# A change to a kernel

A Trainium2 kernel in raw Bass for eight cores. Each change is traced through the code before it is run; then its result is given, and at the end why.

## The inputs

From the reference program:

~~~python
D_MODEL = 1024
BATCH = 1
SEQ = 1024
DEPTH = 2
GRID_W = 64
CTX_LEN = 256
CONV_WIDTH = 512
CONV_K = 3
N_HEADS = 8
N_KV_HEADS = 2
GROUP = N_HEADS // N_KV_HEADS
HEAD_DIM = 64
ATTN_WIDTH = N_HEADS * HEAD_DIM
KV_WIDTH = N_KV_HEADS * HEAD_DIM
WINDOW = 128
BLOCK = 128
ROPE_THETA = 10000.0
ROPE_FREQS = HEAD_DIM // 4
EPS = 1e-6
NEG = -1e30
IN_COLS = 4 * CONV_WIDTH + 2 * ATTN_WIDTH + 2 * KV_WIDTH + 2 * D_MODEL
kernel_name = "hybrid_conv_swa_dit_block"
_drawn_inputs = setup_inputs
def setup_inputs(seed: int = 0) -> dict:
    key = jax.random.key(seed)
    ks = jax.random.split(key, 14)
    nrm = jax.random.normal
    f32 = jnp.float32
    return {
        "x": nrm(ks[0], (BATCH, SEQ, D_MODEL), f32),
        "c": nrm(ks[1], (BATCH, D_MODEL), f32),
        "ctx": nrm(ks[2], (BATCH, CTX_LEN, D_MODEL), f32),
        "c_ctx": nrm(ks[3], (D_MODEL,), f32),
        "norm_w": 1.0 + 0.02 * nrm(ks[4], (DEPTH, D_MODEL), f32),
        "w_mod": nrm(ks[5], (DEPTH, D_MODEL, 3 * D_MODEL), f32) * (0.5 * D_MODEL ** -0.5),
        "b_mod": 0.01 * nrm(ks[6], (DEPTH, 3 * D_MODEL), f32),
        "w_in": nrm(ks[7], (DEPTH, D_MODEL, IN_COLS), f32) * D_MODEL ** -0.5,
        "conv_w": nrm(ks[8], (DEPTH, CONV_K, CONV_WIDTH), f32) * CONV_K ** -0.5,
        "w_a_out": nrm(ks[9], (DEPTH, CONV_WIDTH, D_MODEL), f32) * CONV_WIDTH ** -0.5,
        "w_b_out": nrm(ks[10], (DEPTH, ATTN_WIDTH, D_MODEL), f32) * ATTN_WIDTH ** -0.5,
        "attn_sink": 0.5 * nrm(ks[11], (DEPTH, N_HEADS), f32),
        "w_o": nrm(ks[12], (DEPTH, D_MODEL, D_MODEL), f32) * D_MODEL ** -0.5,
        "final_norm_w": 1.0 + 0.02 * nrm(ks[13], (D_MODEL,), f32),
    }
def setup_inputs(seed=0):
    import zlib
    import numpy as np
    out = dict(_drawn_inputs(seed))
    spreads = {}
    factors = {'ctx': 5.613, 'norm_w': 7.302, 'b_mod': 6.476, 'attn_sink': 8.0, 'final_norm_w': 2.742}
    for name, (base, spread) in spreads.items():
        noise = np.random.default_rng([zlib.crc32(name.encode()), seed]).standard_normal(out[name].shape)
        drawn = base * np.exp(spread * noise) if base else spread * noise
        out[name] = __import__('jax').numpy.asarray(drawn.astype(out[name].dtype))
    for name, factor in factors.items():
        out[name] = (out[name] * factor).astype(out[name].dtype)
    return out
~~~

## The kernel

This version passes the check below. Parts that the changes do not touch are left out, as marked.

~~~python
import concourse.bass as bass
import numpy as np
from concourse import mybir
from contextlib import ExitStack
F32 = mybir.dt.float32
F32R = mybir.dt.float32r
BF16 = mybir.dt.bfloat16
ACT = mybir.ActivationFunctionType
ALU = mybir.AluOpType
AX = mybir.AxisListType
CORES = 8
D, SEQ, CTX, DEPTH, GRID_W = 1024, 1024, 256, 2, 64
CONV, CONV_K, HEADS, KV_HEADS, HD = 512, 3, 8, 2, 64
ATT, BLK, EPS, NEG = HEADS * HD, 128, 1e-6, -1e30
SCALE = HD ** -0.5
P = 128
KT = D // P
CT = CONV // P
PAIRS = HEADS // 2
BANK = 512
# ... lines 21 to 27 left out
WIN = 5 * BLK
LAT = 3 * BLK
MAIN = LAT + 2
OUTER = WIN - MAIN
HALF = OUTER // 2
STORE = MAIN + CTX
MIX = LAT + CTX
KEYS = WIN + CTX
CTX_BLK = WIN // BLK
OWN = 2 * BLK - HALF
V_C = 0
V_NW = V_C + 2 * KT
V_BM = V_NW + DEPTH * KT
V_CW = V_BM + DEPTH * 3 * KT
V_FN = V_CW + DEPTH * CONV_K * CT
# ... lines 43 to 45 left out
V_ALL = V_SEL + 2
RAW = 4
WS = 3
MORE = 2 * WS
BANKS = 4
EARLY = 2
XCHUNKS = 4
XK = KT // XCHUNKS
GROUPS, ROWS = 4, 32
CHUNK = KEYS // GROUPS
MID = 5
# ... lines 57 to 63 stand in the diff
        self.kind, self.layer, self.i, self.split = kind, layer, i, split
        self.parts = []
        self.raw = self.u = self.begins = self.ends = self.mod = None
    def ws(self):
        return self.u if self.u <= WS else (self.u - 1) % WS
# ... lines 69 to 72 left out
class Pair:
    def __init__(self, n, layer, tiles):
        self.n, self.layer, self.tiles = n, layer, tiles
        self.rows_after = self.sum_after = 0
    def early(self):
# ... lines 78 to 80 left out
        self.n, self.layer, self.pair, self.block = n, layer, pair, block
        lat = block < CTX_BLK
        self.keys = ([block - 1, block, block + 1] if lat else []) + [CTX_BLK, CTX_BLK + 1]
# ... lines 84 to 89 left out
        self.part = Part(2 * BLK)
class Plan:
    def __init__(self):
        self.items, self.tiles, self.pairs, self.steps = [], [], [], []
# ... lines 94 to 96 left out
    def new_tile(self, kind, layer, i, split=False):
# ... lines 98 to 106 left out
        if kind in "vk":
# ... lines 108 to 110 left out
        elif kind in ("wa", "wb"):
# ... lines 112 to 115 left out
        elif kind in ("wo", "wc"):
            spans = [(LAT, "h", 1, 0)] if kind == "wo" else [(CTX, "h", MAIN, LAT)]
        elif kind in ("C", "U"):
# ... lines 119 to 128 left out
    def build(self):
        it = self.items
        due = []
        for layer in range(DEPTH):
# ... lines 133 to 144 left out
            def fill(n):
                while n > 0 and (begun or todo):
                    if not begun:
                        kind, i = todo.pop(0)
                        begun.extend(self.tile(kind, layer, i))
                    slot = begun.pop(0)
                    if slot[1].kind == "Z" and not begun:
                        convolve()
                    it.append(slot)
                    if slot[1].kind == "U" and not begun:
                        conv.append(slot[1])
                    n -= 1 if slot[1].kind != "wa" or layer else 0.5
# ... lines 157 to 159 left out
            def modulate(n=1):
                for _ in range(n):
                    if not rows and firsts:
                        at, i = firsts.pop(0)
# ... lines 164 to 174 left out
            def queries(pair):
                slots = self.tile("q", layer, pair)
                return slots, [("stack", slots[0][1], n) for n in range(len(slots))]
            if layer == 0:
                k, v = self.tile("k", 0, 0), self.tile("v", 0, 0)
                slots, stacks = queries(0)
                keys = k[0][1]
                early = [self.pair(0, j, KT + j) for j in range(KT)]
                def rows_at(j):
                    return [("row", early[j], 0), ("row", early[j], 1)] if j < KT else []
                def summed(j):
                    return [("modsum", early[j]), ("modk", j), ("norm0", j)] if j < KT else []
# ... lines 187 to 205 stand in the diff
                v, k = self.tile("v", 1, 0), self.tile("k", 1, 0)
                qs = [queries(pair) for pair in range(3)]
                it += [wc[0], ("stat", 1, 0), wc[1], wc[2], ("rstd", 1, 0)]
                while due:
                    it.append(("modsum", due.pop(0)))
# ... lines 211 to 220 left out
                keys = k[0][1]
# ... lines 222 to 226 left out
            for pair in range(PAIRS):
                for block in blocks:
                    st = self.step(layer, pair, block)
                    it.append(("scores", st))
                    stacks = []
                    if layer and pair + 1 < PAIRS:
                        stacks = qs[pair + 1][1]
                    if layer == 0 and block == blocks[-1] and pair + 1 < PAIRS:
                        fill(len(begun))
                        slots, stacks = queries(pair + 1)
# ... lines 237 to 253 left out
            for i in range(KT // 2):
                for kind, j in (("gb", 2 * i), ("gb", 2 * i + 1)):
                    it += self.tile(kind, layer, j)
# ... lines 257 to 265 left out
            for j in range(KT):
                it += self.tile("wo", layer, j)
                if layer == 0:
                    modulate()
            if layer == 0:
# ... lines 271 to 277 stand in the diff
        for n, item in enumerate(self.items):
            if item[0] == "row":
                t = item[1].tiles[item[2]]
                t.mod, self.mods = self.mods, self.mods + 1
                t.begins = t.ends = n
# ... lines 283 to 291 left out
            if item[0] in ("slot", "av"):
# ... lines 293 to 299 left out
                else:
                    part.s, part.bank, part.turn = slots, ring % BANKS, ring // BANKS
                    slots, ring = slots + 1, ring + 1
            if item[0] == "slot":
                t, part = item[1], item[1].parts[item[2]]
                if t.kind in "kq" and (part.src == "o" or part.col != MAIN):
                    part.rope, ropes = ropes, ropes + 1
                if t.kind in ("Z", "zb"):
                    part.tanh, tanhs = tanhs, tanhs + 1
                    if item[2] == 0:
                        self.th_tiles.append(t)
# ... lines 311 to 329 stand in the diff
            self.low_after.setdefault(low, []).append(t)
            self.split_after.setdefault(after, []).append(t)
            t.begins = after
        self.tiles.sort(key=lambda t: t.begins)
        for n, t in enumerate(self.tiles):
            t.raw = n
        self.tables_after = max(t.raw for pair in self.pairs if pair.early() for t in pair.tiles)
        early = {t.raw for pair in self.pairs if pair.early() for t in pair.tiles}
        last_split = [[t for t in self.split if t.ws() == w][-1] for w in range(WS)]
# ... lines 339 to 354 stand in the diff
            if RAW <= t.slot < RAW + MORE and not before:
                self.raw_before[t.raw] = last_split[(t.slot - RAW) // 2]
# ... lines 357 to 362 stand in the diff
    def find(self, kind, layer, i):
        return next(t for t in self.tiles if (t.kind, t.layer, t.i) == (kind, layer, i))
def norm_parts(layer):
    if layer == 0:
        return [("x", 0, MAIN, 0), ("x", MAIN, CTX, MAIN), ("o", 0, OUTER, STORE)]
# ... lines 368 to 374 left out
def build(nc, plan, xs_in, xo_in, vec_in, cos_in, sin_in, mask_in, wt, out):
    stack = ExitStack()
    with stack:
        def sb(name, shape, dt=F32):
            return stack.enter_context(nc.sbuf_tensor(name, shape, dt))
# ... lines 380 to 387 left out
        ident, ident_b, ones = sb("ident", [P, P]), sb("ident_b", [P, P], BF16), sb("ones", [P, P])
        mask = sb("mask", [P, 6, BLK], BF16)
        cos_s, sin_s = sb("cos_s", [P, WIN]), sb("sin_s", [P, WIN])
        eps = sb("eps", [P, 1])
        vec = sb("vec", [P, V_ALL])
# ... lines 393 to 399 stand in the diff
        z0 = zone([("more", [P, MORE, KT * P], F32)], [("ws", [P, WS, 2, KT * P], F32R)])
        more, ws = z0["more"], z0["ws"]
        hS = sb("hS", [P, 2, KT, STORE], F32R)
        z6 = zone([("mid", [P, MID, KT * P], F32)],
                  [("kS", [P, 2, KV_HEADS, KEYS], F32R), ("v_all", [P, KEYS // BLK, KV_HEADS, P], F32R)])
        mid, kS, v_all = z6["mid"], z6["kS"], z6["v_all"]
        z5 = zone([("early", [P, EARLY, KT * P], F32)], [("szb", [P, PAIRS, MIX], F32)])
        early, szb = z5["early"], z5["szb"]
# ... lines 408 to 425 left out
        yS, xs, yf, h_own, x_own = (z1[n] for n in ("yS", "xs", "yf", "h_own", "x_own"))
        xo, vraw, k_raw, k_shuf, k_out, m = (z2[n] for n in ("xo", "vraw", "k_raw", "k_shuf", "k_out", "m"))
# ... lines 428 to 431 left out
        pp = stack.enter_context(nc.psum_tensor("pp", [P, BANKS, BANK], F32))
        pS = stack.enter_context(nc.psum_tensor("pS", [P, 3 * BANK], F32))
        pM = stack.enter_context(nc.psum_tensor("pM", [P, BANK], F32))
        def sem(name):
# ... lines 436 to 444 stand in the diff
        mm_done = sem("mm_done")
        slot_read = sems("slot_read", BANKS + 2)
# ... lines 447 to 454 stand in the diff
            sem(n) for n in ("rope_cos", "rope_shuf", "rope_sin", "rope_out", "st_hi", "st_lo"))
        v_turned, v_hi, v_lo = sem("v_turned"), sem("v_hi"), sem("v_lo")
        scores_done, mx_ready, negm_ready, sinkin_ready, exp_done, den_ready, rden_ready, p_ready = (
            sem(n) for n in ("scores_done", "mx_ready", "negm_ready", "sinkin_ready", "exp_done",
                             "den_ready", "rden_ready", "p_ready"))
        turn_done, pt_hi, pt_lo, half_ready, att_done = (
            sem(n) for n in ("turn_done", "pt_hi", "pt_lo", "half_ready", "att_done"))
        tanh_done, pads_zero, conv_step, y_hi, y_lo = (
            sem(n) for n in ("tanh_done", "pads_zero", "conv_step", "y_hi", "y_lo"))
        m_done, m_hi, x1_got, x_kept, xw_ready, out_ready, out_sent = (
            sem(n) for n in ("m_done", "m_hi", "x1_got", "x_kept", "xw_ready", "out_ready", "out_sent"))
# ... lines 466 to 470 left out
        def wait_summed(eng, part):
            eng.wait_ge(mm_done, part.s + 1)
# ... lines 473 to 480 left out
        def conv_cols(part, n):
            if n:
                return slice(part.pos, part.pos + part.w)
            at = part.pos and MAIN
# ... lines 485 to 499 left out
        def m_before(layer, d, n):
            return 2 * d + n if layer == 0 else 2 * KT + d
# ... lines 502 to 508 stand in the diff
            return 3 * k + part if layer == 0 else 3 * KT + part * KT + k
        def h_of(part):
            return hO if part.src == "o" else hS
        def squares(k):
# ... lines 513 to 520 stand in the diff
        def stat_before(layer):
            return sum(STATS[n] for n in range(layer))
        def raw_tile(t):
            if t.slot < RAW:
                return raw[:, t.slot]
# ... lines 526 to 537 left out
        def wait_split(eng, t):
            eng.wait_ge(w_lo[t.ws()], t.ws_turn())
# ... lines 540 to 553 left out
        x_av = {layer: [st for st in plan.steps if st.layer == layer][-1].part for layer in range(DEPTH)}
# ... lines 555 to 559 left out
        def rope_cols(t, part):
            at = MAIN if part.src == "o" else part.col
            return slice(at, at + part.w)
        def rope_places(t, part):
            if t.kind == "k":
                at = part.pos - CTX if part.src == "o" else part.pos
                places = [(k_raw, part.pos), (k_shuf, at), (k_out, at)]
            else:
                places = [(tensor, part.pos) for tensor in (q_raw, q_shuf, q_out)]
            if part.rope is None:
                places = places[:1]
            return [tensor[:, at:at + part.w] for tensor, at in places]
# ... lines 572 to 584 left out
        def runs(blocks):
            out_ = []
            for n, b in enumerate(blocks):
                if out_ and out_[-1][1] + out_[-1][2] == b:
                    out_[-1][2] += 1
                else:
                    out_.append([n, b, 1])
            return out_
        @block.sync
        def _(sp):
            def load(t):
# ... lines 596 to 605 stand in the diff
                k = slice(n * XK, (n + 1) * XK)
                sp.dma_start(xs[:, k], xs_in[:, k]).then_inc(x_got[n], 16)
                sp.dma_start(xo[:, k], xo_in[:, k]).then_inc(x_got[n], 16)
            for t in plan.tiles:
                load(t)
                if t.raw == plan.tables_after:
                    sp.dma_start(cos_s[:], cos_in).then_inc(tab_got, 16)
                    sp.dma_start(sin_s[:], sin_in).then_inc(tab_got, 16)
                    sp.dma_start(mask_f[:], mask_in).then_inc(tab_got, 16)
            for h in range(2):
                sp.wait_ge(out_ready, h + 1)
                k = slice(h * KT // 2, (h + 1) * KT // 2)
                sp.dma_start(out[:, k], h_own[:, k, 0:BLK]).then_inc(out_sent, 16)
            sp.wait_ge(out_sent, 32)
        @block.gpsimd
        def _(pool):
            for t, value in ((silu_p, 0.0), (ident, 0.0), (ident_b, 0.0), (ones, 1.0), (eps, EPS)):
                pool.memset(t[:], value).then_inc(const_ready, 1)
            pool.wait_ge(const_ready, 3)
            for mat in (ident, ident_b):
                pool.affine_select(out=mat[:], in_=mat[:], compare_op=ALU.not_equal, fill=1.0,
                                   base=0, pattern=[[-1, P]], channel_multiplier=1)\
                    .then_inc(const_ready, 1)
        @block.scalar
        def _(act):
            def split_after(n):
                for t in plan.split_after.get(n, []):
                    if t.ws_before() is not None:
                        wait_used(act, plan.split[t.ws_before()])
                    wait_raw(act, t)
# ... lines 636 to 642 stand in the diff
                wait_roped(t, part)
                if t.layer:
                    act.wait_ge(scores_done, steps_before(1, 0))
                    for before in plan.mid_last[:4]:
                        wait_raw_free(act, before)
                else:
                    wait_used(act, plan.split[WS])
# ... lines 650 to 664 left out
            def take_raw(t, part):
                wait_summed(act, part)
                if t.kind == "q" and q_before(t):
                    act.wait_ge(st_lo, q_before(t).parts[-1].stack + 1)
# ... lines 669 to 672 left out
            act.wait_ge(vec_got, 16)
            act.activation(silu_t[:], vec[:, V_C:V_C + 2 * KT], ACT.Tanh, scale=0.5).then_inc(silu_tanh, 1)
            act.preload_act_table(ACT.Sqrt)
            for at, item in enumerate(plan.items):
# ... lines 677 to 682 stand in the diff
                    act.activation(to[:, 0:STORE], xs[:, k, :], ACT.Square).then_inc(sq_ready, 1)
                    act.activation(to[:, STORE:KEYS], xo[:, k, :], ACT.Square).then_inc(sq_ready, 1)
                elif kind == "stat":
                    layer, n = item[1:]
                    a, w = stat_parts(1)[n] if layer else (0, CHUNK)
                    act.wait_ge(const_ready, 7)
                    act.wait_ge(sum_done, stat_before(layer) + n + 1)
                    act.activation(acc[:, a:a + w] if layer else grouped(), pS[:, n * BANK:n * BANK + w], ACT.Sqrt,
                                   bias=eps[:, 0:1], scale=1.0 / D).then_inc(rms_ready, 1)
                elif kind == "spread":
                    for h in range(2):
                        act.wait_ge(spread_done, h + 1)
                        act.activation(acc[:, 2 * h * CHUNK:2 * (h + 1) * CHUNK].rearrange("p (g t) -> p g t", g=2),
                                       pp[:, 2 * h:2 * h + 2, 0:CHUNK], ACT.Copy, scale=1.0 / ROWS)\
                            .then_inc(acc_ready, 1)
                elif kind == "table":
                    act.preload_act_table(ACT.Exp)
                elif kind == "own":
                    for k in range(KT):
                        act.wait_ge(own_t, k + 1)
                        act.activation(h_own[:, k, :], h_own[:, k, :], ACT.Identity,
                                       bias=modv[:, 1, k, 0:1]).then_inc(own_ready, 1)
                elif kind == "row":
                    pair, e = item[1:]
                    if e:
# ... lines 708 to 716 stand in the diff
                        act.wait_ge(xn_ready, norm_before(0, part, k) + 1)
                        act.activation((hS if name == "x" else hO)[:, 0, k, col:col + w], hf[:, part, 0:w],
# ... lines 719 to 725 stand in the diff
                        act.activation(x_own[:], x1[:, :, OWN:OWN + BLK], ACT.Copy).then_inc(x_kept, 1)
                    _, col, w, _ = norm_parts(layer)[part]
                    s = 1 if col == MAIN else 0
                    for k in range(k0, k1):
# ... lines 730 to 733 left out
                        act.activation(hS[:, 0, k, col:col + w], h, ACT.Identity, bias=shift)\
                            .then_inc(hh_ready, 1)
# ... lines 736 to 814 left out
                elif kind == "scores":
# ... lines 816 to 820 left out
                    for h in range(2):
                        act.activation(prob[:, h, 0:st.W], pS[:, h * st.W:(h + 1) * st.W], ACT.Exp,
                                       bias=negm[:, b, h:h + 1], scale=SCALE,
# ... lines 824 to 852 left out
                elif kind == "final":
                    act.wait_ge(sum_done, stat_before(2) + 1)
                    act.activation(acc[:, 0:BLK], pS[:, 0:BLK], ACT.Sqrt, bias=eps[:, 0:1], scale=1.0 / D)\
                        .then_inc(rms_ready, 1)
                split_after(at)
        @block.vector
        def _(dve):
            def rope(t, part):
                before, shuf, after = rope_places(t, part)
                dve.wait_ge(tab_got, 48)
                wait_read(dve, part)
                dve.tensor_tensor(after, before, cos_s[:, rope_cols(t, part)], ALU.mult).then_inc(rope_cos, 1)
# ... lines 865 to 877 stand in the diff
                    for a, b, n in key_cols(t, part):
                        for g in range(KV_HEADS):
                            own = slice(g * HD, (g + 1) * HD)
# ... lines 881 to 893 left out
            def low(t):
# ... lines 895 to 907 left out
            def lowered(layer, part, k, h):
                name, col, w, _ = norm_parts(layer)[part]
                s = 1 if col == MAIN else 0
                to = hS if name == "x" else hO
# ... lines 912 to 916 left out
            def convolve(t):
# ... lines 918 to 932 left out
                elif layer or i:
                    split = ya_before(CT if layer else i)
                    dve.wait_ge(y_lo, split)
                    dve.wait_ge(y_hi, split)
                w = BLK if layer else STORE
                for tap in range(CONV_K):
                    at = V_CW + (layer * CONV_K + tap) * CT + i
# ... lines 940 to 942 left out
                    else:
                        dve.scalar_tensor_tensor(out=cv[:, 0:w], in0=cu[:, tap:tap + w],
                                                 scalar=vec[:, at:at + 1], in1=cv[:, 0:w],
                                                 op0=ALU.mult, op1=ALU.add).then_inc(conv_step, 1)
                    dve.wait_ge(conv_step, conv_at(layer, i, tap + 2))
# ... lines 948 to 953 stand in the diff
                                     in0=silu_t[:].rearrange("p (s k) -> p s k", s=2), scalar=1.0,
                                     in1=vec[:, V_C:V_C + 2 * KT].rearrange("p (s k) -> p s k", s=2),
                                     op0=ALU.add, op1=ALU.mult).then_inc(silu_ready, 1)
# ... lines 957 to 978 stand in the diff
                            dve.wait_ge(hl_ready, norm_before(0, part, k - 1) + 1)
                        scaled(0, part, k, hf[:, part])
                        if k == part == 0:
                            low(plan.split[0])
                    lowered(0, 0, k, hf[:, 0])
                    if k:
                        dve.wait_ge(hl_ready, norm_before(0, 2, k - 1) + 1)
# ... lines 986 to 988 left out
                    if k == KT - 1:
                        dve.wait_ge(hl_ready, 3 * KT)
# ... lines 991 to 996 left out
                elif kind == "modv":
                    layer, t0, t1 = item[1:]
                    first = layer * 3 * KT + t0
# ... lines 1000 to 1007 left out
                    last.then_inc(modv_ready, 1)
                    dve.wait_ge(modv_ready, group)
                    if layer:
# ... lines 1011 to 1015 left out
                        last.then_inc(moda_ready, 1)
                    if item[3] == 3 * KT:
                        g = modv[:, layer, 2 * KT:3 * KT, 0:1 if layer else 2]
                        dve.tensor_scalar(g, g, 0.25, None, ALU.mult).then_inc(modg_ready, 1)
                elif kind == "rstd":
                    layer, n = item[1:]
# ... lines 1022 to 1028 stand in the diff
                        dve.scalar_tensor_tensor(out=h_own[:, k, :], in0=x1[:, k, c],
                                                 scalar=mod_a[:, 1, k, 0:1], in1=acc[:, c],
# ... lines 1031 to 1037 stand in the diff
                        if part * KT + k >= 4:
                            dve.wait_ge(hl_ready, n - 3)
                        scaled(layer, part, k, hf1[:, n % 4])
# ... lines 1041 to 1043 left out
                elif kind == "slot":
# ... lines 1045 to 1057 left out
                    elif t.kind in ("Z", "zb"):
# ... lines 1059 to 1063 left out
                        to = th[:, c] if t.kind == "Z" else szb[:, t.i, mix(part)]
# ... lines 1065 to 1072 left out
                    elif t.kind == "B":
# ... lines 1074 to 1076 left out
                        to = yf[:, t.i, :] if layer else cv[:, c]
# ... lines 1078 to 1200 left out
        def _(pe):
# ... lines 1202 to 1224 left out
            def project(t, n):
# ... lines 1226 to 1235 left out
                for k in range(kts):
# ... lines 1237 to 1239 left out
                    if t.split:
                        a = {"h": hS, "o": hO, "y": yS}[part.src]
                        hi, lo = halves(t, 0)[:, at:at + P], halves(t, 1)[:, at:at + P]
# ... lines 1243 to 1265 left out
            for item in plan.items:
# ... lines 1267 to 1280 left out
                elif kind == "modsum":
                    pair = item[1]
                    pe.wait_ge(rows_kept, pair.n + 1)
                    wait(pe, modv_ready, pair.sum_after)
                    for e, t in enumerate(pair.tiles):
                        at = 2 * (t.layer * 3 * KT + t.i)
                        last = pe.matmul(pM[:, at:at + 2], rows_s[:, e * P:(e + 1) * P], vec[:, V_SEL:V_SEL + 2],
                                         start=True, stop=True)
                    last.then_inc(mod_done, 1)
# ... lines 1290 to 1296 stand in the diff
                elif kind == "spread":
                    pe.wait_ge(rstd_ready, 1)
                    for g in range(GROUPS):
                        rows = slice(g * ROWS, (g + 1) * ROWS)
                        last = pe.matmul(pp[:, g, 0:CHUNK], ones[rows, :], grouped()[rows, :], start=True, stop=True)
                        if g % 2:
                            last.then_inc(spread_done, 1)
                elif kind == "first":
                    kind, k = item[1:]
# ... lines 1306 to 1320 stand in the diff
                    layer, n = item[1:]
                    a, w = stat_parts(layer)[n]
                    pe.wait_ge(sq_added, added_before(0, KT, n))
                    pe.wait_ge(pt_lo, next(st for st in plan.steps if st.layer == layer).rounds0)
                    pe.matmul(pS[:, n * BANK:n * BANK + w], ones[:], acc[:, a:a + w],
                              start=True, stop=True).then_inc(sum_done, 1)
# ... lines 1327 to 1329 left out
                elif kind == "vturn":
# ... lines 1331 to 1335 left out
                    for r in range(V_ROUNDS[layer]):
                        for n, b in enumerate(blocks[4 * r:4 * r + 4]):
                            at = r * BANK + n * BLK
# ... lines 1339 to 1361 left out
                elif kind == "turn":
                    st = item[1]
                    pe.wait_ge(p_ready, 2 * st.n + 2)
                    for r in range(st.rounds):
                        for t in range(2 * r, min(2 * r + 2, len(st.keys))):
                            for h in range(2):
                                at = (2 * t + h) * BLK
# ... lines 1369 to 1420 left out
    plan = Plan()
# ... lines 1422 to 1428 left out
        kind, layer, i = t.kind, t.layer, t.i
        if kind in ("wa", "wb"):
# ... lines 1431 to 1441 left out
    for core in range(CORES):
        win = padded[core * BLK:core * BLK + WIN]
        main = np.concatenate([win[HALF:HALF + MAIN], ctx[0]])
        outer = np.concatenate([win[:HALF], win[HALF + MAIN:]])
        cos_t, sin_t = rope_tables(core)
        vec = np.concatenate([channels(a) for a in (c, c_ctx, norm_w, b_mod, conv_w, final_norm_w)]
                             + [np.broadcast_to(attn_sink.reshape(1, -1), (P, DEPTH * HEADS)), edges(core), row_places()],
                             axis=1)
# ... lines 1450 to 1456 left out
~~~

## The check

Each version is built for the chip and then run in the instruction-level simulator with its race detector on. The run must end, and the outputs must be finite and agree with the reference within bounds. A version can fail by a data race, a semaphore race, a deadlock, NaN or inf, wrong values, a read of memory that it has not written, or a refusal by the build. The simulator fills memory that was never written with NaN and refuses most reads of bytes that still belong to an earlier tile.

## Change 1, to the kernel above

~~~diff
--- before.py
+++ after.py
@@ -57,7 +57,7 @@
 class Part:
     def __init__(self, w, src=None, col=None, pos=None):
         self.w, self.src, self.col, self.pos = w, src, col, pos
-        self.rope = self.rotated = self.stack = None
+        self.rope = self.stack = None
         self.off, self.frees, self.turn = 0, True, 0
 class Tile:
     def __init__(self, kind, layer, i, split):
@@ -187,19 +187,20 @@
                 def first(kind, j):
                     return [("first", kind, j)]
                 it += [("square", j) for j in range(KT)]
-                it += [("stat", 0, 0), ("rstd", 0, 0), ("spread",)]
-                it += rows_at(0) + summed(0) + first("k", 0) + rows_at(1) + summed(1)
-                it += first("v", 0) + first("k", 1) + first("v", 1) + first("q", 0) + rows_at(2) + first("q", 1)
-                it += summed(2) + rows_at(3)
-                for j in range(2, KT):
-                    it += first("k", j) + summed(j + 1) + rows_at(j + 2) + first("v", j) + first("q", j)
-                it += [("table",)] + k + v + slots
+                it += [("stat", 0, 0), ("rstd", 0, 0), ("table",)] + rows_at(0) + [("spread",)] + summed(0) + rows_at(1)
+                it += first("k", 0) + summed(1) + first("v", 0) + rows_at(2) + first("k", 1) + summed(2)
+                it += first("v", 1) + rows_at(3) + first("k", 2) + summed(3) + first("v", 2) + first("q", 0)
+                it += rows_at(4) + first("q", 1) + summed(4) + first("k", 3) + first("q", 2) + first("v", 3)
+                it += rows_at(5) + first("q", 3)
+                for j in range(4, KT):
+                    it += summed(j + 1) + first("k", j) + first("v", j) + rows_at(j + 2) + first("q", j)
+                it += k + slots + v + [("stack", keys, 0)]
                 fill(1)
+                it.append(("stack", keys, 1))
+                fill(1)
+                it += [("stack", keys, 2), ("vturn", 0)] + stacks
+                fill(3)
                 modulate()
-                it.append(("vturn", 0))
-                fill(1)
-                it += stacks + [("stack", keys, n) for n in range(3)]
-                fill(3)
                 blocks, n_fill = [1, 2, 3, CTX_BLK, CTX_BLK + 1], (2, 1)
             else:
                 wc = [self.tile("wc", 0, j)[0] for j in range(KT)]
@@ -271,7 +272,7 @@
                 modulate(2 * len(firsts) + len(rows))
         it.append(("final",))
     def number(self):
-        slots = ring = ropes = rotated = stacks = splits = tanhs = 0
+        slots = ring = ropes = stacks = splits = tanhs = 0
         self.mods_before = {}
         self.th_tiles = []
         self.raw_before = {}
@@ -311,19 +312,24 @@
             if item[0] == "stack":
                 part = item[1].parts[item[2]]
                 part.stack, stacks = stacks, stacks + 1
-                if part.rope is not None:
-                    part.rotated, rotated = rotated, rotated + 1
         self.split = [t for t in self.tiles if t.split]
         for t in self.split:
             t.u, splits = splits, splits + 1
         self.split_after, self.low_after = {}, {}
-        at = {item[0:1] + (item[1].n,) if item[0] == "modsum" else item: n for n, item in enumerate(self.items)
-              if item[0] in ("modsum", "modk", "norm0")}
-        opening = [(at["modsum", 0], None), (at["modsum", 1], at["modk", 1]), (at["norm0", 1], at["norm0", 1]),
-                   (at["norm0", 5], at["norm0", 5])]
+        at = {}
+        for n, item in enumerate(self.items):
+            if item[0] == "modsum":
+                at["modsum", item[1].n] = n
+            elif item[0] in ("modk", "norm0"):
+                at[item] = n
+            elif item[0] == "stack" and item[1].layer == 0 and item[1].i == 0:
+                at["stack", item[1].kind, item[2]] = n
+        placed = [(at["modk", 0], None), (at["norm0", 0], at["norm0", 0]), (at["norm0", 2], at["norm0", 2]),
+                  (at["norm0", 6], at["norm0", 6]), (at["stack", "k", 0], at["stack", "k", 0]),
+                  (at["stack", "k", 2], at["stack", "k", 2]), (at["stack", "q", 1], at["stack", "q", 1])]
         for t in self.split:
-            if t.u <= WS:
-                after, low = opening[t.u]
+            if t.u < len(placed):
+                after, low = placed[t.u]
             else:
                 after = self.split[t.ws_before()].ends
                 low = next(n for n in range(after + 1, len(self.items)) if self.items[n][0] in ("slot", "norm"))
@@ -339,16 +345,21 @@
         attended = max(n for n, item in enumerate(self.items) if item[0] == "av" and item[1].layer == 0)
         keyed = next(n for n, item in enumerate(self.items)
                      if item[0] == "vturn" and item[1] or item[0] == "stack" and (item[1].kind, item[1].layer) == ("k", 1))
+        self.attended = attended
         users = [[] for _ in range(RAW + MORE + EARLY + MID)]
-        free = [-1] * RAW + [last_split[n // 2].ends for n in range(MORE)] + [-1] * EARLY + [attended] * MID
+        free = [-1] * RAW + [last_split[n // 2].ends for n in range(MORE)] + [-1] * (EARLY + MID)
         for t in self.tiles:
             def allowed(slot):
                 if RAW <= slot < RAW + MORE:
                     return last_split[(slot - RAW) // 2].raw < t.raw
                 if slot >= RAW + MORE + EARLY:
-                    return t.begins > attended and t.ends < keyed
+                    soon = t.begins < self.split[WS].begins or slot >= RAW + MORE + EARLY + 2
+                    return t.raw in early and soon or t.begins > attended and t.ends < keyed
                 return slot < RAW or t.raw in early
-            t.slot = min(filter(allowed, range(RAW + MORE + EARLY + MID)), key=lambda slot: free[slot])
+            def order(slot):
+                late = slot >= RAW + MORE + EARLY and t.raw not in early
+                return max(free[slot], attended) if late else free[slot], slot if t.raw not in early else -slot
+            t.slot = min(filter(allowed, range(RAW + MORE + EARLY + MID)), key=order)
             free[t.slot] = t.begins if t.split else t.ends
             before = users[t.slot]
             self.raw_before[t.raw] = before[-1] if before else None
@@ -357,6 +368,8 @@
             t.raw_use = len(before)
             before.append(t)
         self.mid_last = [users[n][-1] for n in range(RAW + MORE + EARLY, RAW + MORE + EARLY + MID)]
+    def after_attention(self, t, before):
+        return t.begins > self.attended and (before is None or before.begins < self.attended)
     def last(self, kind, layer, i=None):
         return [t for t in self.tiles if t.kind == kind and t.layer == layer
                 and i in (None, t.i)][-1].parts[-1]
@@ -393,7 +406,7 @@
         silu_t, silu_p = sb("silu_t", [P, 2 * KT]), sb("silu_p", [P, KT, ROWS])
         rows_s = sb("rows_s", [P, 2 * P])
         modv, mod_a = sb("modv", [P, DEPTH, 3 * KT, 2]), sb("mod_a", [P, DEPTH, KT, 2])
-        nsink = sb("nsink", [P, DEPTH * HEADS])
+        nsink, nw_b = sb("nsink", [P, DEPTH * HEADS]), sb("nw_b", [P, 2, KT])
         mx, negm, sinkin, sinkexp, rsum, rden = (
             sb(n, [P, 2, 2]) for n in ("mx", "negm", "sinkin", "sinkexp", "rsum", "rden"))
         raw = sb("raw", [P, RAW, KT * P])
@@ -436,9 +449,9 @@
             return stack.enter_context(nc.semaphore(name))
         def sems(name, n):
             return [sem(f"{name}{i}") for i in range(n)]
-        const_ready, vec_got, tab_got, silu_tanh, silu_ready, mask_ready, nsink_ready = (
+        const_ready, vec_got, tab_got, silu_tanh, silu_ready, mask_ready, nsink_ready, half_bias = (
             sem(n) for n in ("const_ready", "vec_got", "tab_got", "silu_tanh", "silu_ready",
-                             "mask_ready", "nsink_ready"))
+                             "mask_ready", "nsink_ready", "half_bias"))
         x_got = sems("x_got", XCHUNKS)
         raw_got = sems("raw_got", RAW + MORE + EARLY + MID)
         w_hi, w_lo = sem("w_hi"), sems("w_lo", WS + 1)
@@ -447,8 +460,8 @@
         row_done, rows_kept, mod_done, modv_ready, moda_ready, modg_ready, own_t, own_ready = (
             sem(n) for n in ("row_done", "rows_kept", "mod_done", "modv_ready", "moda_ready", "modg_ready",
                              "own_t", "own_ready"))
-        sq_ready, sq_used, sq_added, sum_done, rms_ready, rstd_ready, spread_done, acc_ready = (
-            sem(n) for n in ("sq_ready", "sq_used", "sq_added", "sum_done", "rms_ready", "rstd_ready",
+        sq_ready, sqv_ready, sq_used, sq_added, sum_done, rms_ready, rstd_ready, spread_done, acc_ready = (
+            sem(n) for n in ("sq_ready", "sqv_ready", "sq_used", "sq_added", "sum_done", "rms_ready", "rstd_ready",
                              "spread_done", "acc_ready"))
         xn_ready, hh_ready, hl_ready = (sem(n) for n in ("xn_ready", "hh_ready", "hl_ready"))
         rope_cos, rope_shuf, rope_sin, rope_out, st_hi, st_lo = (
@@ -502,7 +515,7 @@
         def sq_before(layer, j, n):
             if layer < 0:
                 return 2 * j + n
-            return 2 * KT + (2 * layer + n) * KT + j
+            return 2 * KT - 2 + (2 * layer + n) * KT + j
         def added_before(layer, j, n):
             return (KT - 1) * (2 * layer + n) + max(j - 1, 0)
         def norm_before(layer, part, k):
@@ -513,8 +526,6 @@
             return acc if k % 3 == 2 else sq[:, k % 3]
         def grouped():
             return sq[:, 1, CHUNK:2 * CHUNK]
-        def moda_count(layer, k):
-            return k + 1 if layer == 0 else KT + 1
         def rows_of(pair):
             return pS[:, 2 * BANK:2 * BANK + 2 * P] if pair.early() else pM[:, P:3 * P]
         STATS = {0: 1, 1: 2, 2: 1}
@@ -596,10 +607,10 @@
                 before = plan.raw_before[t.raw]
                 if RAW <= t.slot < RAW + MORE and before:
                     wait_used(sp, before)
+                elif t.slot >= RAW + MORE + EARLY and plan.after_attention(t, before):
+                    wait_summed(sp, x_av[0])
                 elif before:
                     wait_raw_free(sp, before)
-                elif t.slot >= RAW + MORE + EARLY:
-                    wait_summed(sp, x_av[0])
                 sp.dma_start(raw_tile(t), wt[t.raw]).then_inc(raw_got[t.slot], 16)
             sp.dma_start(vec[:], vec_in).then_inc(vec_got, 16)
             for n in range(XCHUNKS):
@@ -636,7 +647,7 @@
                     act.activation(halves(t, 0), raw_tile(t), ACT.Copy).then_inc(w_hi, 1)
             def wait_roped(t, part):
                 if part.rope is not None:
-                    act.wait_ge(rope_out, part.rotated + 1)
+                    act.wait_ge(rope_out, part.rope + 1)
                 else:
                     wait_read(act, part)
             def stack_k(t, part):
@@ -677,6 +688,8 @@
                 kind = item[0]
                 if kind == "square":
                     k = item[1]
+                    if k == KT - 1:
+                        continue
                     act.wait_ge(x_got[k // XK], 32)
                     to = squares(k)
                     wait(act, sq_used, k - 2)
@@ -708,9 +721,17 @@
                         act.wait_ge(row_done, pair.tiles[1].mod + 1)
                         wait(act, mod_done, pair.n)
                         act.activation(rows_s[:], rows_of(pair), ACT.Copy).then_inc(rows_kept, 1)
+                elif kind == "modk":
+                    k = item[1]
+                    act.wait_ge(mod_done, plan.mods_before[item])
+                    act.wait_ge(half_bias, 2)
+                    act.activation(modv[:, 0, k, :], pM[:, 2 * k:2 * k + 2], ACT.Identity,
+                                   bias=vec[:, V_BM + k:V_BM + k + 1], scale=0.5)
+                    act.activation(mod_a[:, 0, k, :], pM[:, 2 * (KT + k):2 * (KT + k) + 2], ACT.Identity,
+                                   bias=nw_b[:, 1, k:k + 1], scale=nw_b[:, 0, k:k + 1]).then_inc(modv_ready, 1)
                 elif kind == "norm0":
                     k = item[1]
-                    act.wait_ge(moda_ready, moda_count(0, k))
+                    act.wait_ge(modv_ready, k + 1)
                     for part in range(3):
                         name, col, w, _ = norm_parts(0)[part]
                         s = 1 if col == MAIN else 0
@@ -719,7 +740,7 @@
                                        ACT.Identity, bias=modv[:, 0, k, s:s + 1]).then_inc(hh_ready, 1)
                 elif kind == "norm":
                     layer, part, k0, k1 = item[1:]
-                    act.wait_ge(moda_ready, moda_count(layer, 0))
+                    act.wait_ge(moda_ready, 1)
                     if layer:
                         wait_summed(act, plan.last("wc" if part else "wo", 0))
                     if (layer, part) == (1, 1):
@@ -865,13 +886,12 @@
                 dve.stream_shuffle(shuf, before, list(range(16, 32)) + list(range(16))).then_inc(rope_shuf, 1)
                 dve.wait_ge(rope_shuf, part.rope + 1)
                 dve.tensor_tensor(shuf, shuf, sin_s[:, rope_cols(t, part)], ALU.mult).then_inc(rope_sin, 1)
+                dve.wait_ge(rope_cos, part.rope + 1)
+                dve.wait_ge(rope_sin, part.rope + 1)
+                dve.tensor_tensor(after, after, shuf, ALU.add).then_inc(rope_out, 1)
             def stack_low(t, part):
                 if part.rope is not None:
-                    _, shuf, after = rope_places(t, part)
-                    dve.wait_ge(rope_cos, part.rope + 1)
-                    dve.wait_ge(rope_sin, part.rope + 1)
-                    dve.tensor_tensor(after, after, shuf, ALU.add).then_inc(rope_out, 1)
-                    dve.wait_ge(rope_out, part.rotated + 1)
+                    dve.wait_ge(rope_out, part.rope + 1)
                 dve.wait_ge(st_hi, part.stack + 1)
                 r = roped(t, part)
                 if t.kind == "k":
@@ -948,6 +968,9 @@
             dve.wait_ge(vec_got, 16)
             dve.tensor_scalar(nsink[:], vec[:, V_SINK:V_SINK + DEPTH * HEADS], -1.0, None, ALU.mult)\
                 .then_inc(nsink_ready, 1)
+            dve.tensor_scalar(nw_b[:, 0, :], vec[:, V_NW:V_NW + KT], 0.5, None, ALU.mult).then_inc(half_bias, 1)
+            dve.scalar_tensor_tensor(out=nw_b[:, 1, :], in0=vec[:, V_BM + KT:V_BM + 2 * KT], scalar=1.0,
+                                     in1=vec[:, V_NW:V_NW + KT], op0=ALU.add, op1=ALU.mult).then_inc(half_bias, 1)
             dve.wait_ge(silu_tanh, 1)
             dve.wait_ge(const_ready, 1)
             dve.scalar_tensor_tensor(out=silu_p[:, :, 0:2].rearrange("p k s -> p s k"),
@@ -957,22 +980,16 @@
             dve.wait_ge(silu_ready, 1)
             for at, item in enumerate(plan.items):
                 kind = item[0]
-                if kind == "modk":
+                if kind == "square" and item[1] == KT - 1:
                     k = item[1]
-                    dve.wait_ge(mod_done, plan.mods_before[item])
-                    for t in (k, KT + k):
-                        last = dve.scalar_tensor_tensor(
-                            out=modv[:, 0, t, :], in0=pM[:, 2 * t:2 * t + 2], scalar=0.5,
-                            in1=vec[:, V_BM + t:V_BM + t + 1].broadcast_to([P, 2]), op0=ALU.mult, op1=ALU.add)
-                    last.then_inc(modv_ready, 1)
-                    dve.wait_ge(modv_ready, k + 1)
-                    dve.scalar_tensor_tensor(
-                        out=mod_a[:, 0, k, :], in0=modv[:, 0, KT + k, :], scalar=1.0,
-                        in1=vec[:, V_NW + k:V_NW + k + 1].broadcast_to([P, 2]), op0=ALU.add, op1=ALU.mult)\
-                        .then_inc(moda_ready, 1)
+                    dve.wait_ge(x_got[k // XK], 32)
+                    to = squares(k)
+                    dve.wait_ge(sq_used, k - 2)
+                    dve.tensor_tensor(to[:, 0:STORE], xs[:, k, :], xs[:, k, :], ALU.mult).then_inc(sqv_ready, 1)
+                    dve.tensor_tensor(to[:, STORE:KEYS], xo[:, k, :], xo[:, k, :], ALU.mult).then_inc(sqv_ready, 1)
                 elif kind == "norm0":
                     k = item[1]
-                    dve.wait_ge(moda_ready, moda_count(0, k))
+                    dve.wait_ge(modv_ready, k + 1)
                     for part in range(2):
                         dve.wait_ge(acc_ready, part + 1)
                         if k:
@@ -1022,7 +1039,7 @@
                     a, w = stat_parts(1)[n]
                     reciprocal(layer, n, acc[:, a:a + w] if layer else grouped())
                 elif kind == "own":
-                    dve.wait_ge(moda_ready, moda_count(1, 0))
+                    dve.wait_ge(moda_ready, 1)
                     dve.wait_ge(rstd_ready, stat_before(1) + 1)
                     c = slice(OWN - 1, OWN + BLK + 1)
                     for k in range(KT):
@@ -1031,7 +1048,7 @@
                                                  op0=ALU.mult, op1=ALU.mult).then_inc(own_t, 1)
                 elif kind == "norm":
                     layer, part, k0, k1 = item[1:]
-                    dve.wait_ge(moda_ready, moda_count(layer, 0))
+                    dve.wait_ge(moda_ready, 1)
                     dve.wait_ge(rstd_ready, stat_before(layer) + part + 1)
                     for k in range(k0, k1):
                         n = norm_before(layer, part, k)
@@ -1290,7 +1307,11 @@
                 elif kind == "square":
                     k = item[1]
                     for g in range(GROUPS):
-                        pe.wait_ge(sq_ready, sq_before(-1, k, int((g + 1) * CHUNK > STORE)) + 1)
+                        outer = int((g + 1) * CHUNK > STORE)
+                        if k == KT - 1:
+                            pe.wait_ge(sqv_ready, outer + 1)
+                        else:
+                            pe.wait_ge(sq_ready, sq_before(-1, k, outer) + 1)
                         last = pe.matmul(pS[g * ROWS:(g + 1) * ROWS, 0:CHUNK], ones[:, 0:ROWS],
                                          squares(k)[:, g * CHUNK:(g + 1) * CHUNK], start=(k == 0), stop=(k == KT - 1))
                     last.then_inc(sum_done if k == KT - 1 else sq_used, 1)
@@ -1306,15 +1327,18 @@
                     t = plan.find(kind, 0, 0)
                     if k == 0:
                         pe.wait_ge(acc_ready, 2)
-                        wait_split(pe, t)
+                        pe.wait_ge(w_hi, t.u + 1)
                     for n, part in enumerate(t.parts):
-                        pe.wait_ge(hl_ready, norm_before(0, n, k) + 1)
+                        pe.wait_ge(hh_ready, norm_before(0, n, k) + 1)
                         o = src(part)
                         a, c = h_of(part), slice(part.col, part.col + part.w)
                         hi, lo = (halves(t, x)[:, k * P:(k + 1) * P] for x in range(2))
                         pe.matmul(o, hi, a[:, 0, k, c], start=(k == 0 and n < 2), stop=False, skip_group_check=True)
-                        pe.matmul(o, hi, a[:, 1, k, c], start=False, stop=False, skip_group_check=True)
-                        last = pe.matmul(o, lo, a[:, 0, k, c], start=False, stop=(k == KT - 1), skip_group_check=True)
+                        if k == n == 0:
+                            wait_split(pe, t)
+                        pe.matmul(o, lo, a[:, 0, k, c], start=False, stop=False, skip_group_check=True)
+                        pe.wait_ge(hl_ready, norm_before(0, n, k) + 1)
+                        last = pe.matmul(o, hi, a[:, 1, k, c], start=False, stop=(k == KT - 1), skip_group_check=True)
                         if k == KT - 1 and part.frees:
                             last.then_inc(mm_done, 1)
                 elif kind == "stat" and item[1]:
~~~

### Trace

1. Hunks in order.
- `rotated` goes from `Part` and from `number`.
- The opening item list is reordered: `table` earlier, `spread` after `rows_at(0)`, slots as `k + slots + v`, key stacks before `vturn`.
- `opening` becomes `placed`, seven split tiles.
- `mid` slots open to early tiles (`soon`, `order`, `after_attention`).
- `nw_b` [P,2,KT], `half_bias` and `sqv_ready` are added.
- `sq_before` loses 2; `moda_count` goes.
- ACT skips square 7 and gains `modk`; `norm0` waits on `modv_ready`.
- DVE: the rope add moves into `rope`, square 7 arrives, `modk` leaves.
- PE: `square` waits `sqv_ready`; `first` does hi·h, lo·h, hi·low with separate waits.

2. Square 7. `squares(7)`: 7 % 3 = 1, so `sq[:, 1]`, last used by k = 4. `dve.wait_ge(sq_used, k - 2)` waits 5, meaning k = 0..4 are consumed. Loads: chunk 7 // 2 = 3, waited at 32. PE: STORE = 642, CHUNK = 224; g = 0, 1 wait `sqv_ready` 1 and g = 2, 3 wait 2 (672 > 642). ACT makes 14 increments for k = 0..6, and `2 * KT - 2` = 14. The later `grouped()` write into `sq[:, 1]` follows `sum_done`, raised by PE after its square 7 read. ACT's `continue` also jumps over `split_after(at)`: is anything placed there? The seven placed indices are modk, norm0 and stack items, and later ones are ends of slots, so nothing is lost.

3. `modk` on ACT. modv = 0.5·pM + bm. mod_a = pM·0.5nw + (1 + bm)·nw, which equals (0.5·pM + bm + 1)·nw. `nw_b` row 0 is 0.5nw and row 1 is (bm + 1)·nw, from `V_BM + KT:V_BM + 2 * KT`, layer 0's scale third. Both writes raise `half_bias` and ACT waits 2. Bias and scale are [P,1] SBUF operands, a form the Trainium skill gives for ACTIVATE. The first activation carries no increment; the second raises `modv_ready`. The ScalarE queue is strict FIFO, and `norm0` on ACT and on DVE waits `modv_ready >= k + 1`.

4. Who else increments `modv_ready`? DVE's `modv` does, with `dve.wait_ge(modv_ready, group)`. DVE's norm0 7 waits 8 before those items, so ACT's eight come first and no wait is met by the wrong engine. `moda_ready` now counts only the layer 1 increment: the old count was KT + 1 = 9, the new one 1. The row `modv[:, 0, KT + k]` is no longer written; no printed line reads it.

5. pM bank: PE's modsum of pair j+1 writes the bank ACT reads in modk j. PE's `wait(pe, modv_ready, pair.sum_after)` stands between them; the computation of `sum_after` is left out, but `modv_ready` still rises once per modk. Early rows lie in pS bank 2, away from pM.

6. ACT tables: `table` loads Exp after stat 0's Sqrt. What follows in the opening is Copy and Identity, which the Trainium skill lists as filler in every set.

7. Opening order. Rows 1 follow summed(0), rows 2 summed(1), rows 3 summed(2), rows 4 summed(3), rows 5 summed(4), rows 6 summed(5) at j = 4. ACT's copy of row j waits `mod_done >= j`, and modsum j−1 is earlier in PE order, so there is no cycle. `spread` needs `rstd_ready`, which DVE raises without needing rows.

8. `first`. hi waits `w_hi >= t.u + 1`; splits happen as u0 modk 0, u1 norm0 0, u2 norm0 2, so the count matches the tile. First v 0 comes after norm0 0, and first q 0 after norm0 2. hi·h waits `hh_ready`, lo·h waits the split at k = n = 0, hi·low waits `hl_ready`. The stop flag moves to the last product. The same three products remain.

9. `mid` holding early tiles. `mid` shares bytes with `kS` and `v_all`. ACT's first stack waits `wait_used(act, plan.split[WS])`, whose matmuls come after every early row on PE's queue; matmuls complete in program order. Tile u = 3 is split at norm0 6. ACT has by then passed each earlier row copy behind `row_done`; row 7 comes later (j = 5) and `soon` keeps it to mid slots 2 and up. Where the fourth split's halves lie is left out, yet the guard fits two mid slots. Late tiles there wait `x_av[0]` through `after_attention`, or the previous user.

10. Deadlock over stack k 0? ACT stops there until PE has used split[3], whose slots are in the following fills. Its hi and lo halves were made at norm0 6. PE's two `fill(1)` slots come before `vturn`, need banks whose raw reads precede the stack on ACT, and do not need u4, which is split after that stack. With two parts the tile ends within them; its span lines are left out.

11. rope. `part.rope` is numbered in slot order and DVE ropes in slot order, so `rope_out >= part.rope + 1` is the right count. The add waits `rope_cos` and `rope_sin`. `after` was already written in `rope`, so its reuse hazard is no earlier than before.

12. Slot order against matmul order. The last trip j = 7 issues first k, v, q, each raising `mm_done`; slots now run k, q, v. If q's parts took s = 2, 3 by slot order, `wait_ge(mm_done, 3)` would be met by v's increment and ACT would read q's bank while PE writes it. The printed numbering `slots, ring % BANKS` is the `else` branch; the branch that numbers q's parts is left out. Whether it counts in item order or by kind cannot be settled here.

13. Weighing. Every printed dependency closes. The one open place is step 12, a possible data race resting on unseen lines; step 10's part count is a lesser one. The riskiest visible new access is early raw tiles in the bytes of `kS`, closed by `wait_used(act, plan.split[WS])`. The forecast is a pass with real doubt; a failure would most likely be a data race on q's bank.

Verdict before the run: it passes the check (chance of passing: 63 in 100).

### Result

The version failed with a data race.

~~~text
PsumBankConflict: PSUM bank conflict (core 0): Activation READ(pS) and the earlier PE WRITE(pS) both use PSUM bank 4, partitions 0-31, and nothing orders them: the earlier instruction is PE instruction #369 and engine Activation is only synchronized with PE instructions through #360.
Prior Instruction I-4302 :  PE Matmult out=[dt.float32@pS_set:[[1536, 128], [1, 384]]] in=[dt.float32r@hS_set+9631:[[10272, 128], [1, 384]], dt.float32r@ws_set+4992:[[6144, 128], [1, 128]]] start_tensor_calc=False stop_tensor_calc=True tile_size=(128, 128) tile_position=(0, 0)  update:S[mm_done]++1
Current Instruction I-575 : ACT Activation out=[dt.float32@q_raw_set:[[640, 128], [1, 384]]] in=[dt.float32@pS_set:[[1536, 128], [1, 384]], 0, 1, 0] func=ActivationFunctionType.Copy  update:S[slot_read4]++1
~~~

## Trying a fix

Step 12 found this fault. The prior write has `ws_set+4992` = 2 * 2048 + 7 * 128, so it is q's hi half at `k` = 7. ACT's copy to `q_raw` is synchronized only through #360, nine matmuls earlier, which fits v's first part raising `mm_done`.

~~~diff
--- before.py
+++ after.py
@@ -194,5 +194,5 @@
                 it += rows_at(5) + first("q", 3)
                 for j in range(4, KT):
-                    it += summed(j + 1) + first("k", j) + first("v", j) + rows_at(j + 2) + first("q", j)
+                    it += summed(j + 1) + first("k", j) + first("q", j) + rows_at(j + 2) + first("v", j)
                 it += k + slots + v + [("stack", keys, 0)]
                 fill(1)
~~~

Only the trip at `KT - 1` raises `mm_done`, and it now finishes k, q, v, the order of `k + slots + v`. Each wait for `part.s + 1` then names its own matmul, and q is still evacuated before v. The swap adds no instruction; q's weights are split at norm0 2, well before j = 4. The remaining risk is a second fault, such as the early reuse of `mid` or the wait at the first key stack. Chance of passing: 77 in 100.

The patched version passed the check.

The pass bears out the order of `mm_done` as the fault; the patched version was not run on a chip. The patch cures it by making the last trip finish k, q, v, and adds no wait. It also swaps q and v on trips 4 to 6, where `first` increments nothing, so a swap at `KT - 1` alone was the narrower place. The tie of #360 to v's first part rests on left-out lines.

## Why change 1 failed

The rule comes from the code: `mm_done` is one counter, and `eng.wait_ge(mm_done, part.s + 1)` names a tile only if PE increments in the order of `part.s`. The increments of the opening tiles come under `if k == KT - 1 and part.frees`. Before the change, `k + v + slots` matched the last trip's k, v, q.

A chip has the same missing order. The Trainium skill's page "PSUM — Partial Sum Buffer" says that a TensorE write against a ScalarE read in one bank × quadrant raises `PSUM_COLLISION` and mostly gives the reader wrong data if they overlap; without overlap ACT could copy an unfinished sum.

The trace in hindsight. Step 12 raised the exact fault and then left it: "Whether it counts in item order or by kind cannot be settled here." The printed `for n, item in enumerate(self.items)` encloses `if item[0] in ("slot", "av")`, and `slots, ring = slots + 1, ring + 1` advances inside it, so the printed count follows the item list. The left-out branch stands in the same loop, which makes item order the likely reading there too. The move from `k + v + slots` to `k + slots + v` in the same hunk, set beside an unchanged k, v, q last trip, showed the likely disagreement before the run. The step's s = 2, 3 was only supposed, since k's number of freeing parts is not printed; the fault does not depend on that number.

Step 13 named the place rightly, "a failure would most likely be a data race on q's bank"; its error is the forecast of a pass while step 12 stood open. Step 8 read the `first` items, yet compared only their operand waits and products, not the order of their `mm_done` increments.

To carry over. When a change reorders items from which a shared counter's wait values are numbered, list the increments in the producer's issue order and compare them with the new numbers one by one, here on the last trip, where `first` increments `mm_done`.
